# A change to a kernel

A Trainium2 kernel in raw Bass. Each change is traced through the code before it is run; then its result is given, and at the end why.

## The inputs

From the reference program:

~~~python
D_MODEL = 1024
BATCH = 1
SEQ = 512
DEPTH = 1
HEAD_DIM = 64
N_HEADS_SB = 8
N_HEADS_FOX = 8
D_SB = N_HEADS_SB * HEAD_DIM
D_FOX = N_HEADS_FOX * HEAD_DIM
D_FF = 2816
CONV_WIDTH = 3
Q_BLOCK = 128
LN_EPS = 1e-5
DEEPNORM_ALPHA = (2.0 * DEPTH) ** 0.25
DEEPNORM_BETA = (8.0 * DEPTH) ** -0.25
FORGET_BIAS_MEAN = 3.0
SPLIT_SIZES = (D_SB, D_SB, D_SB, D_FOX, D_FOX, D_FOX, N_HEADS_FOX, D_MODEL, D_MODEL)
SPLIT_POINTS = tuple(int(v) for v in np.cumsum(SPLIT_SIZES)[:-1])
N_IN = int(sum(SPLIT_SIZES))
kernel_name = 'hybrid_stickbreak_fox_convglu_deepnorm'
_drawn_inputs = setup_inputs
def setup_inputs(seed: int = 0) -> dict:
    key = jax.random.key(seed)
    ks = jax.random.split(key, 16)
    f32 = jnp.float32
    x = jax.random.normal(ks[0], (BATCH, SEQ, D_MODEL), f32)
    col_scale = np.ones((N_IN,), np.float32)
    bounds = (0,) + SPLIT_POINTS + (N_IN,)
    for idx in (2, 5):
        col_scale[bounds[idx]:bounds[idx + 1]] = DEEPNORM_BETA
    bias_offset = np.zeros((N_IN,), np.float32)
    bias_offset[bounds[6]:bounds[7]] = FORGET_BIAS_MEAN
    w_in = jax.random.normal(ks[1], (DEPTH, D_MODEL, N_IN), f32) * D_MODEL ** -0.5 * jnp.asarray(col_scale)
    b_in = 0.02 * jax.random.normal(ks[2], (DEPTH, N_IN), f32) + jnp.asarray(bias_offset)
    w_proj_sb = jax.random.normal(ks[3], (DEPTH, D_SB, D_MODEL), f32) * D_SB ** -0.5 * DEEPNORM_BETA
    w_proj_fox = jax.random.normal(ks[4], (DEPTH, D_FOX, D_MODEL), f32) * D_FOX ** -0.5 * DEEPNORM_BETA
    w_out = jax.random.normal(ks[5], (DEPTH, D_MODEL, D_MODEL), f32) * D_MODEL ** -0.5 * DEEPNORM_BETA
    ln1_g = 1.0 + 0.02 * jax.random.normal(ks[6], (DEPTH, D_MODEL), f32)
    ln1_b = 0.02 * jax.random.normal(ks[7], (DEPTH, D_MODEL), f32)
    w_up = jax.random.normal(ks[8], (DEPTH, D_MODEL, 2 * D_FF), f32) * D_MODEL ** -0.5
    w_conv = jax.random.normal(ks[9], (DEPTH, CONV_WIDTH, D_FF), f32) * CONV_WIDTH ** -0.5
    b_conv = 0.02 * jax.random.normal(ks[10], (DEPTH, D_FF), f32)
    w_down = jax.random.normal(ks[11], (DEPTH, D_FF, D_MODEL), f32) * D_FF ** -0.5 * DEEPNORM_BETA
    ln2_g = 1.0 + 0.02 * jax.random.normal(ks[12], (DEPTH, D_MODEL), f32)
    ln2_b = 0.02 * jax.random.normal(ks[13], (DEPTH, D_MODEL), f32)
    return {'x': x, 'w_in': w_in, 'b_in': b_in, 'w_proj_sb': w_proj_sb,
            'w_proj_fox': w_proj_fox, 'w_out': w_out, 'ln1_g': ln1_g, 'ln1_b': ln1_b,
            'w_up': w_up, 'w_conv': w_conv, 'b_conv': b_conv, 'w_down': w_down,
            'ln2_g': ln2_g, 'ln2_b': ln2_b}
def setup_inputs(seed=0):
    import zlib
    import numpy as np
    out = dict(_drawn_inputs(seed))
    spreads = {}
    factors = {'ln1_b': 2.741, 'b_conv': 8.0, 'ln2_g': 2.892, 'ln2_b': 2.747}
    for name, (base, spread) in spreads.items():
        noise = np.random.default_rng([zlib.crc32(name.encode()), seed]).standard_normal(out[name].shape)
        drawn = base * np.exp(spread * noise) if base else spread * noise
        out[name] = __import__('jax').numpy.asarray(drawn.astype(out[name].dtype))
    for name, factor in factors.items():
        out[name] = (out[name] * factor).astype(out[name].dtype)
    return out
~~~

## The kernel

This version passes the check below. Parts that the changes do not touch are left out, as marked.

~~~python
import concourse.bass as bass
from concourse import mybir
from contextlib import ExitStack
P = 128
D_MODEL = 1024
SEQ = 512
HEAD_DIM = 64
D_SB = 512
D_FOX = 512
N_FORGET = 8
D_FF = 2816
CONV_WIDTH = 3
LN_EPS = 1e-5
ALPHA = 2.0 ** 0.25
KB = D_MODEL // P
SB = SEQ // P
FB = D_FF // P
PAIRS = D_SB // P
HALVES = 2 * PAIRS
NG = 2 * KB
BIG = 1e30
N_F = KB
N_QK0 = N_F + 1
N_PAIR = N_QK0 + 4
N_LAST = N_PAIR + 8 * (PAIRS - 1)
N_MERGE = N_LAST + 4
N_UP = N_MERGE + 2 * KB
N_DOWN = N_UP + 2 * FB
N_BLOCKS = N_DOWN + FB
# ... lines 30 to 32 left out
COL_G = COL_QK + 4 * PAIRS
COL_F = COL_G + NG
COL_CW = COL_F + 1
COL_CB = COL_CW + CONV_WIDTH * FB
COL_SEL = COL_CB + FB
# ... lines 38 to 41 left out
FLAT = 1280
def layer(nc, xT, x_tok, w_stream, cols, rows, square, out):
# ... lines 44 to 46 left out
    K = 1024
# ... lines 48 to 56 left out
    xT_hi = at("xT_hi", [P, KB, SEQ], f32r, area_x)
    xT_lo = at("xT_lo", [P, KB, SEQ], f32r, area_x + 16 * K)
    mT_hi = at("mT_hi", [P, KB, SEQ], f32r, area_x)
    mT_lo = at("mT_lo", [P, KB, SEQ], f32r, area_x + 16 * K)
    a_hi = at("a_hi", [P, W_SLOTS, SEQ], f32r, area_x)
    a_lo = at("a_lo", [P, W_SLOTS, SEQ], f32r, area_x + 8 * K)
    oT_hi = at("oT_hi", [P, KB, SEQ], f32r, area_o)
    oT_lo = at("oT_lo", [P, KB, SEQ], f32r, area_o + 16 * K)
    x1T_hi = at("x1T_hi", [P, KB, SEQ], f32r, area_o)
    x1T_lo = at("x1T_lo", [P, KB, SEQ], f32r, area_o + 16 * K)
    xT_raw = at("xT_raw", [P, KB, SEQ], f32, area_g)
    f_e = at("f_e", [P, SEQ], f32, area_g + 16 * K)
    f_min = at("f_min", [P, SEQ], f32, area_g + 18 * K)
    f_log = at("f_log", [P, SEQ], f32, area_g + 20 * K)
    f_zero = at("f_zero", [P, SEQ], f32, area_g + 22 * K)
    f_cum = at("f_cum", [P, SEQ], f32, area_g + 24 * K)
    f_hi = at("f_hi", [P, SEQ], f32r, area_g + 26 * K)
    f_lo = at("f_lo", [P, SEQ], f32r, area_g + 28 * K)
    f_tmp = at("f_tmp", [P, SEQ], f32, area_g + 30 * K)
    g_all = at("g_all", [P, NG, SEQ], f32, area_g)
# ... lines 77 to 79 left out
    qk_hi = at("qk_hi", [P, 4, SEQ], f32r, area_a + 16 * K)
    qk_lo = at("qk_lo", [P, 4, SEQ], f32r, area_a + 24 * K)
    qk_t = at("qk_t", [P, 2, SEQ], f32, area_a + 32 * K)
# ... lines 83 to 85 left out
    sb_lo = at("sb_lo", [P, FLAT], f32r, area_a + 44 * K)
    sb_hi = at("sb_hi", [P, FLAT], f32r, area_a + 49 * K)
    fx_p = at("fx_p", [P, FLAT], f32, area_a + 54 * K)
    fx_hi = at("fx_hi", [P, FLAT], f32r, area_a + 54 * K)
    fx_lo = at("fx_lo", [P, FLAT], f32r, area_a + 59 * K)
    f_rhs = at("f_rhs", [P, SEQ], f32r, area_a + 64 * K)
    f_sel = at("f_sel", [P, SEQ], f32r, area_a + 66 * K)
# ... lines 93 to 96 left out
    mg_t = at("mg_t", [P, 2, SEQ], f32, area_a + 64 * K)
    aT = at("aT", [P, FB, SEQ], f32, area_a)
    conv = at("conv", [P, 2, SEQ], f32, area_a + 44 * K)
    gelu = at("gelu", [P, 2, SEQ], f32, area_a + 48 * K)
    f_lhs = at("f_lhs", [P, SEQ], f32, area_c)
# ... lines 102 to 108 left out
    q_bias = at("q_bias", [P, 4 * PAIRS], f32, small)
    fx_nmax = at("fx_nmax", [P, SB], f32, small + 64)
    fx_sum = at("fx_sum", [P, SB], f32, small + 96)
    fx_rec = at("fx_rec", [P, SB], f32, small + 128)
    bn_parts = at("bn_parts", [P, 2, 6], f32, small + 160)
    bn_mv = at("bn_mv", [P, 2], f32, small + 224)
    ln_var = at("ln_var", [P, 1], f32, small + 256)
    ln_log = at("ln_log", [P, 1], f32, small + 288)
    ln_r0 = at("ln_r0", [P, 1], f32, small + 320)
    ln_nt = at("ln_nt", [P, 1], f32, small + 352)
    ln_r = at("ln_r", [P, 1], f32, small + 384)
# ... lines 120 to 127 stand in the diff
            return ps[:, 512 * i:512 * (i + 1)]
        SB_PS, FX_PS = 0, 3 * 512
        def sem(name):
            return ctx.enter_context(nc.semaphore(name))
        raw_in = [sem(f"raw_in{i}") for i in range(W_SLOTS)]
        x_in = [sem(f"x_in{k}") for k in range(KB)]
        const_in, vb_in, row_in = sem("const_in"), sem("vb_in"), sem("row_in")
        tok_in = [sem(f"tok_in{s}") for s in range(SB)]
        stored = sem("stored")
        hi_ready, lo_ready = sem("hi_ready"), sem("lo_ready")
        block_done = sem("block_done")
        xhi_ready, xlo_ready = sem("xhi_ready"), sem("xlo_ready")
        const_ready = sem("const_ready")
        v_ready = sem("v_ready")
        f_absed, f_exped, f_lned = sem("f_absed"), sem("f_exped"), sem("f_lned")
        f_mined, f_logged, f_cumed = sem("f_mined"), sem("f_logged"), sem("f_cumed")
        f_split, f_lo_done, f_part, f_ready = sem("f_split"), sem("f_lo_done"), sem("f_part"), sem("f_ready")
        block_read = sem("block_read")
        qk_biased, qk_hi_done, qk_split = sem("qk_biased"), sem("qk_hi_done"), sem("qk_split")
        v_hi_done, v_split = sem("v_hi_done"), sem("v_split")
        sel_ready = sem("sel_ready")
        sb_scored, sb_summed, sb_mixed = sem("sb_scored"), sem("sb_summed"), sem("sb_mixed")
        sb_absed, sb_exped, sb_lned, sb_weighed = (sem("sb_absed"), sem("sb_exped"), sem("sb_lned"),
                                                   sem("sb_weighed"))
        sb_soft, sb_soft_hi, sb_soft_split = sem("sb_soft"), sem("sb_soft_hi"), sem("sb_soft_split")
        sb_w_hi, sb_w_split = sem("sb_w_hi"), sem("sb_w_split")
        fx_scored, fx_turned, fx_mixed = sem("fx_scored"), sem("fx_turned"), sem("fx_mixed")
        fx_maxed, fx_exped, fx_inverted, fx_normed = (sem("fx_maxed"), sem("fx_exped"), sem("fx_inverted"),
                                                      sem("fx_normed"))
        fx_w_hi, fx_w_split = sem("fx_w_hi"), sem("fx_w_split")
# ... lines 158 to 164 stand in the diff
                                                                sem("ln_halved"), sem("ln_scale"))
        ln_normed, ln_gained, ln_done = sem("ln_normed"), sem("ln_gained"), sem("ln_done")
        x1_turned, x1_hi_done, x1_split = sem("x1_turned"), sem("x1_hi_done"), sem("x1_split")
        cv_biased, cv_one, cv_done, gelu_done = sem("cv_biased"), sem("cv_one"), sem("cv_done"), sem("gelu_done")
        act_ready, a_hi_done, a_split = sem("act_ready"), sem("a_hi_done"), sem("a_split")
        USED_PAIRS = N_MERGE
# ... lines 171 to 176 stand in the diff
            def load(n, slot):
                sp.dma_start(w_raw[:, slot, :], w_stream[ds(n, 1), :, :].rearrange("o p c -> p (o c)")
                             if not isinstance(n, int) else w_stream[n, :, :]).then_inc(raw_in[slot], 16)
            def load_x(k):
                sp.dma_start(xT_raw[:, k, :], xT[k, :, :]).then_inc(x_in[k], 16)
            for k in range(W_SLOTS):
# ... lines 183 to 186 left out
            sp.dma_start(col[:], cols).then_inc(const_in, 16)
            sp.dma_start(ident[:], square[:, 0, :]).then_inc(const_in, 16)
            sp.dma_start(sq_raw[:], square).then_inc(const_in, 16)
            sp.dma_start(vb_row[:], rows[0, :].partition_broadcast(P)).then_inc(vb_in, 16)
            with sp.Fori(0, (N_LAST + 3 - W_SLOTS) // 4) as i:
                for j in range(4):
                    sp.wait_ge(block_done, 4 * i + (j + 1))
                    load(4 * i + (4 + j), j)
            for n in range(N_LAST + 3, N_MERGE + 3):
                sp.wait_ge(block_done, n - 3)
                load(n, n % 4)
            sp.wait_ge(block_done, N_MERGE)
            load(N_MERGE + 3, (N_MERGE + 3) % 4)
            with sp.Fori(0, 3) as i:
                for j in range(2):
                    sp.wait_ge(block_done, 2 * i + (USED_PAIRS + 1 + j))
                    load(4 * i + (N_MERGE + 4 + 2 * j), (N_MERGE + 2 * j) % 4)
                    sp.wait_ge(lo_ready, 4 * i + (N_MERGE + 2 + 2 * j))
                    load(4 * i + (N_MERGE + 5 + 2 * j), (N_MERGE + 1 + 2 * j) % 4)
            for j in range(2):
                sp.wait_ge(block_done, USED_MERGE - 1 + j)
# ... lines 208 to 214 stand in the diff
                    for r in range(4):
                        sp.dma_start(ln_rows[:, r, :], rows[1 + r, :].partition_broadcast(P)).then_inc(row_in, 16)
            with sp.Fori(0, (N_BLOCKS - N_UP - 4) // 4) as i:
                for j in range(4):
                    sp.wait_ge(block_done, 4 * i + (USED_MERGE + 1 + j))
                    load(4 * i + (N_UP + 4 + j), (N_UP + j) % 4)
            for n in range(N_UP + 4 + (N_BLOCKS - N_UP - 4) // 4 * 4, N_BLOCKS):
                sp.wait_ge(block_done, n - W_SLOTS - UP_LAG + 1)
                load(n, n % 4)
            for s in range(SB):
                sp.wait_ge(ln_done, SB + s + 1)
                sp.dma_start(out[P * s:P * (s + 1), :], x1[:, s, :]).then_inc(stored, 16)
            sp.wait_ge(stored, 16 * SB)
# ... lines 228 to 253 left out
        def _(act):
# ... lines 255 to 258 left out
            def arrived(n, slot, turn):
                act.wait_ge(raw_in[slot], turn * 16 + 16)
            def high(n, slot, turn, used):
                arrived(n, slot, turn)
# ... lines 263 to 282 left out
            def read_qk(pair, j, bank_, done, free):
                act.wait_ge(block_done, done)
                if free is not None:
                    act.wait_ge(qk_split, free)
                bias = (q_bias if j % 2 == 0 else col)[:, ds(pair * 4 + j, 1)]
                nc.scalar.activation(qk_t[:, j % 2, :], bank(bank_), ACT.Identity, bias=bias,
                                     scale=HEAD_DIM ** -0.5 if j % 2 == 0 else 1.0).then_inc(block_read, 1)
            act.wait_ge(const_ready, 1)
            for j in range(4):
                high_in_order(N_QK0 + j + 3)
                read_qk(0, j, 6 + j % 2, N_QK0 + j + 1, j - 1 if j >= 2 else None)
            def read_block(pair, place, blocks, n):
                kind, index, bank_ = blocks[place]
                if kind == "gate":
                    act.wait_ge(block_done, n + 1)
                    nc.scalar.activation(g_all[:, ds(index, 1), :].rearrange("p o c -> p (o c)"), bank(bank_),
                                         ACT.Identity, bias=col[:, ds(COL_G + index, 1)]).then_inc(block_read, 1)
                else:
                    read_qk(pair + 1, index, bank_, n + 1, (pair + 1) * 4 + (index - 1))
# ... lines 302 to 308 stand in the diff
                nc.scalar.activation(sb_t[:], sb_t[:], ACT.Exp, scale=-1.0).then_inc(sb_exped, 1)
                act.wait_ge(sb_exped, h + 1)
                nc.scalar.activation(sb_t[:], sb_t[:], ACT.Ln, bias=1.0).then_inc(sb_lned, 1)
# ... lines 312 to 318 stand in the diff
                    nc.scalar.activation(fx_p[:, off:off + width], ps[:, FX_PS + off:FX_PS + off + width], ACT.Exp,
                                         bias=fx_nmax[:, r:r + 1],
                                         accum_out=fx_sum[:, r:r + 1]).then_inc(fx_exped, 1)
                if 1 in blocks:
                    highs(1)
                    read_block(pair, 1, blocks, at_place[1])
                act.wait_ge(sb_summed, h + 1)
                nc.scalar.activation(sb_t[:], ps[:, SB_PS:SB_PS + FLAT], ACT.Exp).then_inc(sb_weighed, 1)
                if 2 in blocks:
                    highs(2)
                    read_block(pair, 2, blocks, at_place[2])
                act.wait_ge(fx_turned, h + 1)
                nc.scalar.activation(fx_hi[:], ps[:, FX_PS:FX_PS + FLAT], ACT.Copy).then_inc(fx_w_hi, 1)
                if 3 in blocks:
# ... lines 333 to 342 stand in the diff
                    def highs(place, n0=n0, e=e):
                        m = N_PAIR + 4 * e + place + 3
                        high(None, m % 4, pair * 2 + m // 4, pair * 8 + (m - 3))
                    half(pair, e, loop_blocks(pair)[e], n0, highs)
            for e in range(2):
                def highs(place, e=e):
                    n = N_LAST + 2 * e + (place // 2) + 3
                    if n <= N_MERGE:
# ... lines 351 to 358 stand in the diff
                        gate = g_all[:, ds(2 * i + (j + KB * b), 1), :].rearrange("p o c -> p (o c)")
                        nc.scalar.activation(gate, gate, ACT.Sigmoid).then_inc(gated, 1)
                    m = N_MERGE + 1 + 2 * j
                    arrived(None, m % 4, i + m // 4)
                    nc.scalar.activation(wout_hi[:, ds(2 * i + j, 1), :].rearrange("p o c -> p (o c)"),
                                         w_raw[:, m % 4, :], ACT.Copy).then_inc(hi_ready, 1)
# ... lines 365 to 383 left out
            x1_high(SB - 1)
            table(SET_GELU)
            with act.Fori(0, FB // 2) as i:
                for j in range(2):
                    f = 2 * i + j
                    for g in range(2):
# ... lines 390 to 396 stand in the diff
                                         ).then_inc(cv_biased, 1)
                    act.wait_ge(cv_done, f + 1)
# ... lines 399 to 405 stand in the diff
            a_high(0, 0)
            a_high(1, 1)
            for f in range(2):
                a_high(f + 2, f + 2)
                n = N_DOWN + f + 3
                high(n, n % 4, n // 4, n - W_SLOTS - UP_LAG + 1)
            with act.Fori(0, (FB - RESIDENT - 2) // 4) as i:
# ... lines 413 to 417 left out
            for f in range(FB - RESIDENT, FB):
                if f + 2 < FB:
# ... lines 420 to 426 left out
        def _(dve):
            def split_lo(out_lo, whole, part_hi):
                return nc.vector.tensor_tensor(out_lo, whole, plain(part_hi), ALU.subtract)
            for k in range(KB):
                dve.wait_ge(xhi_ready, k + 1)
                split_lo(xT_lo[:, k, :], xT_raw[:, k, :], xT_hi[:, k, :]).then_inc(xlo_ready, 1)
            dve.wait_ge(const_in, 48)
            nc.vector.tensor_scalar(q_bias[:], col[:, COL_QK:COL_QK + 4 * PAIRS], HEAD_DIM ** -0.5, None,
# ... lines 435 to 458 left out
            split_lo(f_lo[:], f_cum[:], f_hi[:]).then_inc(f_lo_done, 1)
            dve.wait_ge(f_lo_done, 1)
            for k, (side, c0) in enumerate(((f_rhs, COL_SEL), (f_lhs, COL_SEL + 3))):
                if k:
                    dve.wait_ge(f_ready, k)
                nc.vector.tensor_scalar(f_tmp[:], plain(f_lo[:]), col[:, c0 + 1:c0 + 2], col[:, c0 + 2:c0 + 3],
                                        ALU.mult, ALU.add).then_inc(f_part, 1)
                dve.wait_ge(f_part, k + 1)
# ... lines 467 to 491 stand in the diff
                        nc.vector.tensor_copy(v_hi[:, b, :, :], v_pair).then_inc(v_hi_done, 1)
                        dve.wait_ge(v_hi_done, pair * 2 + (b + 1))
                        split_lo(v_lo[:, b, :, :], v_pair, v_hi[:, b, :, :]).then_inc(v_split, 1)
                dve.wait_ge(sb_lned, h + 1)
                nc.vector.scalar_tensor_tensor(sb_t[:], ps[:, SB_PS:SB_PS + FLAT], 0.0, sb_t[:], ALU.max,
                                               ALU.add).then_inc(sb_soft, 1)
                dve.wait_ge(sb_soft, h + 1)
# ... lines 499 to 514 stand in the diff
                    off, width = FX_OFF[r], P * (r + 1)
# ... lines 516 to 532 stand in the diff
                    where = (rows_, ds(pair + PAIRS * b, 1))
                    last = split_lo(oT_lo[where].rearrange("p o c -> p (o c)"),
# ... lines 535 to 559 stand in the diff
                                                ALU.mult).then_inc(done, 1)
                    dve.wait_ge(mg_a, d + 1)
                    dve.wait_ge(mg_b, d + 1)
                    nc.vector.tensor_tensor(mg_t[:, 0, :], mg_t[:, 0, :], mg_t[:, 1, :], ALU.add).then_inc(mg_sum, 1)
                    dve.wait_ge(mg_sum, d + 1)
                    m_hi = mT_hi[:, ds(d, 1), :].rearrange("p o c -> p (o c)")
                    nc.vector.tensor_copy(m_hi, mg_t[:, 0, :]).then_inc(mg_hi, 1)
# ... lines 567 to 574 stand in the diff
                    nc.vector.scalar_tensor_tensor(part, part, ALPHA, bank(banks[half_]), ALU.mult,
                                                   ALU.add).then_inc(ln_added, 1)
                for half_ in range(2):
                    dve.wait_ge(ln_added, 2 * k + half_ + 1)
                    nc.vector.bn_stats(bn_parts[:, half_, :],
                                       x1[:, s, 512 * half_:512 * (half_ + 1)]).then_inc(ln_stated, 1)
# ... lines 581 to 599 left out
            def x1_low(s):
                for half_ in range(2):
                    dve.wait_ge(x1_hi_done, 2 * s + half_ + 1)
                    where = (slice(None), slice(4 * half_, 4 * half_ + 4), slice(P * s, P * (s + 1)))
                    split_lo(x1T_lo[where], bank(2 * s + half_).rearrange("p (k c) -> p k c", c=P),
                             x1T_hi[where]).then_inc(x1_split, 1)
            dve.wait_ge(row_in, 64)
            for s in range(SB):
                dve.wait_ge(tok_in[s], 16)
                dve.wait_ge(out_done, s + 1)
                layer_norm(s, s, (2 * s, 2 * s + 1), 0, 1)
                if s > 0:
# ... lines 612 to 618 stand in the diff
                    for t, (before, after) in ((1, (cv_biased, cv_one)), (2, (cv_one, cv_done))):
                        dve.wait_ge(before, f + 1)
                        nc.vector.scalar_tensor_tensor(
                            conv[:, j, t:SEQ], ps[:, 512 * 2 * j:512 * (2 * j + 1) - t],
                            col[:, ds(f * CONV_WIDTH + (COL_CW + CONV_WIDTH - 1 - t), 1)], conv[:, j, t:SEQ],
                            ALU.mult, ALU.add).then_inc(after, 1)
                    dve.wait_ge(gelu_done, f + 1)
# ... lines 626 to 633 stand in the diff
                         a_hi[:, slot, :]).then_inc(a_split, 1)
            for f in range(2):
                a_low(f, f)
            with dve.Fori(0, (FB - 2) // 4) as i:
                for j in range(4):
                    a_low(4 * i + (j + 2), (j + 2) % 4)
# ... lines 640 to 643 left out
        def _(pe):
# ... lines 645 to 652 left out
            def column_block(n, slot, bank_):
                weight_ready(n)
                for k in range(KB):
                    w = (slice(None), slot, slice(P * k, P * (k + 1)))
                    last = split_product(bank(bank_), w_hi[w], w_lo[w], xT_hi[:, k, :], xT_lo[:, k, :],
                                         k == 0, k == KB - 1)
                last.then_inc(block_done, 1)
# ... lines 660 to 667 left out
                last.then_inc(block_done, 1)
            pe.wait_ge(v_ready, 1)
            column_block(N_F, N_F % 4, 0)
            for j in range(4):
                if j < 2:
                    pe.wait_ge(v_ready, 2 + j)
# ... lines 674 to 681 stand in the diff
                    if place not in blocks:
                        return
# ... lines 684 to 712 stand in the diff
                    product(ps[:, o:o + width], f_sel[:, P * r:P * (r + 1)], f_rhs[:, 0:width], start=r > 0)
                for q_part, k_part in ((qk_hi, qk_hi), (qk_hi, qk_lo), (qk_lo, qk_hi)):
                    for r in (3, 2, 1, 0):
                        o, width = FX_PS + FX_OFF[r], P * (r + 1)
                        product(ps[:, o:o + width], q_part[hd, 2, P * r:P * (r + 1)], k_part[hd, 3, 0:width])
                for r in range(SB):
                    o = FX_PS + FX_OFF[r] + P * r
                    last = product(ps[:, o:o + P], ident_bf[:], mask_bf[:, 1, :])
                last.then_inc(fx_scored, 1)
                fill(1)
                pe.wait_ge(sb_soft_split, h + 1)
                for part in (sb_hi, sb_lo):
                    for r in range(SB):
                        o = SB_OFF[r]
                        product(ps[:, SB_PS + o:SB_PS + o + P * (SB - r)], neg_tri[:], part[:, o:o + P * (SB - r)])
                for part in (sb_hi, sb_lo):
                    for r in range(SB - 1):
                        for r2 in range(r + 1, SB):
                            o, o2, width = SB_OFF[r] + P * (r2 - r), SB_OFF[r2], P * (SB - r2)
# ... lines 732 to 738 stand in the diff
                        last = nc.tensor.transpose(ps[:, o:o + P], fx_p[:, FX_OFF[r] + P * c:FX_OFF[r] + P * (c + 1)],
                                                   ident[:])
# ... lines 741 to 749 stand in the diff
                        span = (slice(None), slice(o, o + P * (SB - r)))
# ... lines 751 to 769 stand in the diff
                                             oT_lo[:, k, :], k % PAIRS == 0, k % PAIRS == PAIRS - 1)
                    last.then_inc(block_done, 1)
            def turn(s):
                pe.wait_ge(ln_done, s + 1)
                for k in range(KB):
# ... lines 775 to 781 stand in the diff
                    for k in range(KB):
                        ms = (slice(None), k, slice(P * s, P * (s + 1)))
                        ws = (slice(None), k, slice(512 * half_, 512 * (half_ + 1)))
                        last = split_product(bank(2 * s + half_), mT_hi[ms], mT_lo[ms], wout_hi[ws], wout_lo[ws],
                                             k == 0, k == KB - 1)
                last.then_inc(out_done, 1)
                if s > 0:
                    turn(s - 1)
            turn(SB - 1)
# ... lines 791 to 797 stand in the diff
                        for k in range(KB):
                            w = (slice(None), m % 4, slice(P * k, P * (k + 1)))
                            last = split_product(bank(2 * j + g), w_hi[w], w_lo[w], x1T_hi[:, k, :],
                                                 x1T_lo[:, k, :], k == 0, k == KB - 1)
                        last.then_inc(block_done, 1)
            def down(s, f, slot_a, slot_w):
                for half_ in range(2):
                    as_ = (slice(None), slot_a, slice(P * s, P * (s + 1)))
                    ws = (slice(None), slot_w, slice(512 * half_, 512 * (half_ + 1)))
                    last = split_product(bank(DOWN_BANKS[s][half_]), a_hi[as_], a_lo[as_], w_hi[ws], w_lo[ws],
                                         isinstance(f, int) and f == 0, isinstance(f, int) and f == FB - 1)
                return last
            def down_block(f, slot_a, slot_w):
                pe.wait_ge(a_split, f + 1)
# ... lines 812 to 818 stand in the diff
                down_block(f, f, (N_DOWN + f) % 4)
            with pe.Fori(0, (FB - RESIDENT - 2) // 4) as i:
                for j in range(4):
                    down_block(4 * i + (j + 2), (j + 2) % 4, (N_DOWN + 2 + j) % 4)
            pe.wait_ge(a_split, FB)
            weight_ready(N_BLOCKS - 1)
            for s in range(SB):
                for f in range(FB - RESIDENT, FB):
# ... lines 827 to 832 left out
def loop_blocks(pair):
    gates = {pl: ("gate", pair * 4 + pl, 6 + pl % 2) for pl in range(4)}
    next_qk = {pl: ("qk", pl, 6 + pl % 2) for pl in range(4)}
    return gates, next_qk
LAST_BLOCKS = [{0: ("gate", NG - 4 + 2 * e, 6), 2: ("gate", NG - 3 + 2 * e, 7)} for e in range(2)]
def kernel(x, w_in, b_in, w_proj_sb, w_proj_fox, w_out, ln1_g, ln1_b, w_up, w_conv, b_conv, w_down, ln2_g, ln2_b):
# ... lines 839 to 852 left out
    qk = lambda p: [columns(w_in, c + P * p) for c in (q_sb, k_sb, q_fx, k_fx)]
    gate = lambda g: columns(w_in, g0 + P * g)
    stream += qk(0)
    for p in range(PAIRS - 1):
        stream += [gate(4 * p + j) for j in range(4)] + qk(p + 1)
# ... lines 858 to 860 left out
    for f in range(FB):
        stream += [columns(w_up, P * f), columns(w_up, D_FF + P * f)]
    stream += [w_down[P * f:P * (f + 1)] for f in range(FB)]
# ... lines 864 to 870 left out
    vectors = [b_in[c + P * p:c + P * (p + 1)] for p in range(PAIRS) for c in (q_sb, k_sb, q_fx, k_fx)]
    vectors += [b_in[g0 + P * g:g0 + P * (g + 1)] for g in range(NG)]
    vectors += [b_in[f0:f0 + N_FORGET][head_of]]
    vectors += [w_conv[t, P * f:P * (f + 1)] for f in range(FB) for t in range(CONV_WIDTH)]
    vectors += [b_conv[P * f:P * (f + 1)] for f in range(FB)]
# ... lines 876 to 881 left out
    arrays = {"xT_in": x2.T.reshape(KB, P, SEQ), "x_tok_in": x2, "w_stream_in": np.stack(stream), "cols_in": cols,
# ... lines 883 to 887 left out
    out = nc.dram_tensor("out_dram", (SEQ, D_MODEL), mybir.dt.float32, kind="ExternalOutput").ap()
    layer(nc, *args, out)
    result = run_bass_kernel_spmd(nc, [arrays], core_ids=[0])
    return result.results[0]["out_dram"].reshape(1, SEQ, D_MODEL)
~~~

## The check

Each version is built for the chip and then run in the instruction-level simulator with its race detector on. The run must end, and the outputs must be finite and agree with the reference within bounds. A version can fail by a data race, a semaphore race, a deadlock, NaN or inf, wrong values, a read of memory that it has not written, or a refusal by the build. The simulator fills memory that was never written with NaN and refuses most reads of bytes that still belong to an earlier tile.

## Change 1, to the kernel above

~~~diff
--- before.py
+++ after.py
@@ -120,8 +120,6 @@
     assert COL_MASK + N_FORGET == N_COLS and 4 * N_COLS <= 576
     def plain(ap):
         return ap.bitcast(f32)
-    def q(ap):
-        return ap
     with ExitStack() as ctx:
         ps = ctx.enter_context(nc.psum_tensor("ps", [P, 8 * 512], f32))
         def bank(i):
@@ -158,7 +156,6 @@
         o_hi_done, o_split = [sem("sb_o_hi"), sem("fx_o_hi")], [sem("sb_o_split"), sem("fx_o_split")]
         gated = sem("gated")
         mg_a, mg_b, mg_sum, mg_hi, merged = sem("mg_a"), sem("mg_b"), sem("mg_sum"), sem("mg_hi"), sem("merged")
-        merge_bank_free, up_bank_free = sem("merge_bank_free"), sem("up_bank_free")
         out_done = sem("out_done")
         ln_added, ln_stated, ln_aggred, ln_vared = sem("ln_added"), sem("ln_stated"), sem("ln_aggred"), sem("ln_vared")
         ln_logged, ln_rooted, ln_newton, ln_halved, ln_scale = (sem("ln_logged"), sem("ln_rooted"), sem("ln_newton"),
@@ -171,6 +168,9 @@
         USED_MERGE = USED_PAIRS + KB
         USED_UP = USED_MERGE + 2 * FB
         UP_LAG = N_UP - USED_MERGE
+        FREE = 1
+        FREE_MERGE = 4
+        FREE_ACT = 2
         block = ctx.enter_context(nc.Block())
         @block.sync
         def _(sp):
@@ -208,7 +208,7 @@
                 load(N_UP + 2 * j, (N_UP + 2 * j) % 4)
                 sp.wait_ge(lo_ready, N_UP - 2 + 2 * j)
                 load(N_UP + 1 + 2 * j, (N_UP + 1 + 2 * j) % 4)
-            sp.wait_ge(merged, KB)
+            sp.wait_ge(merged, KB + FREE_MERGE)
             for s in range(SB):
                 sp.dma_start(x1[:, s, :], x_tok[P * s:P * (s + 1), :]).then_inc(tok_in[s], 16)
                 if s == 0:
@@ -302,7 +302,7 @@
             def half(pair, e, blocks, n0, highs):
                 h = pair * 2 + e
                 at_place = {pl: n0 + k for k, pl in enumerate(sorted(blocks))}
-                act.wait_ge(sb_mixed, h)
+                act.wait_ge(sb_mixed, h + FREE)
                 act.wait_ge(sb_scored, h + 1)
                 nc.scalar.activation(sb_t[:], ps[:, SB_PS:SB_PS + FLAT], ACT.Abs).then_inc(sb_absed, 1)
                 act.wait_ge(sb_absed, h + 1)
@@ -312,7 +312,7 @@
                 if 0 in blocks:
                     highs(0)
                     read_block(pair, 0, blocks, at_place[0])
-                act.wait_ge(fx_mixed, h)
+                act.wait_ge(fx_mixed, h + FREE)
                 act.wait_ge(fx_maxed, h * SB + SB)
                 for r in range(SB):
                     off, width = FX_OFF[r], P * (r + 1)
@@ -333,10 +333,12 @@
                     highs(3)
                     read_block(pair, 3, blocks, at_place[3])
                 for b, mixed in ((0, sb_mixed), (1, fx_mixed)):
-                    act.wait_ge(mixed, h + 1)
+                    act.wait_ge(mixed, h + FREE + 1)
                     rows_ = slice(HEAD_DIM * e, HEAD_DIM * (e + 1))
                     nc.scalar.activation(oT_hi[rows_, ds(pair + PAIRS * b, 1), :].rearrange("p o c -> p (o c)"),
                                          ps[rows_, 512 * (6 + b):512 * (7 + b)], ACT.Copy).then_inc(o_hi_done[b], 1)
+            act.sem_inc(sb_weighed, FREE)
+            act.sem_inc(fx_exped, FREE * SB)
             with act.Fori(0, PAIRS - 1) as pair:
                 for e in range(2):
                     n0 = pair * 8 + (N_PAIR + 4 * e)
@@ -351,8 +353,8 @@
                         high_in_order(n)
                 half(PAIRS - 1, e, LAST_BLOCKS[e], N_LAST + 2 * e, highs)
             table(SET_SIGMOID)
-            act.wait_ge(sb_mixed, HALVES)
-            act.wait_ge(fx_mixed, HALVES)
+            act.wait_ge(sb_mixed, HALVES + FREE)
+            act.wait_ge(fx_mixed, HALVES + FREE)
             with act.Fori(0, KB // 2) as i:
                 for j in range(2):
                     for b in range(2):
@@ -390,7 +392,7 @@
                         m = N_UP + 2 * j + g + 3
                         high(None, m % 4, i + m // 4, 4 * i + (m - W_SLOTS - UP_LAG + 1))
                     act.wait_ge(block_done, 4 * i + (USED_MERGE + 2 * j + 1))
-                    act.wait_ge(up_bank_free, f + 1)
+                    act.wait_ge(act_ready, f + 1)
                     nc.scalar.activation(conv[:, j, :], bank(2 * j), ACT.Identity,
                                          bias=col[:, ds(COL_CB + f, 1)],
                                          scale=col[:, ds(f * CONV_WIDTH + (COL_CW + CONV_WIDTH - 1), 1)]
@@ -399,7 +401,7 @@
                     nc.scalar.activation(gelu[:, j, :], conv[:, j, :], ACT.Gelu).then_inc(gelu_done, 1)
             table(SET_LN_EXP)
             def a_high(f, slot):
-                act.wait_ge(act_ready, f + 1)
+                act.wait_ge(act_ready, f + (FREE_ACT + 1))
                 act.wait_ge(block_done, f + (USED_UP - W_SLOTS + 1))
                 nc.scalar.activation(a_hi[:, slot, :], aT[:, ds(f, 1), :].rearrange("p o c -> p (o c)"),
                                      ACT.Copy).then_inc(a_hi_done, 1)
@@ -467,25 +469,27 @@
                 nc.vector.scalar_tensor_tensor(side[:], plain(f_hi[:]), col[:, c0:c0 + 1], f_tmp[:], ALU.mult,
                                                ALU.add).then_inc(f_ready, 1)
             dve.wait_ge(f_ready, 2)
-            def split_qk(j, m):
-                dve.wait_ge(qk_hi_done, m)
-                dve.wait_ge(block_read, READ_OF_QK(m, j))
+            def split_qk(j, m, read):
+                dve.wait_ge(block_read, read)
                 nc.vector.tensor_copy(qk_hi[:, j, :], qk_t[:, j % 2, :]).then_inc(qk_hi_done, 1)
                 dve.wait_ge(qk_hi_done, m + 1)
                 split_lo(qk_lo[:, j, :], qk_t[:, j % 2, :], qk_hi[:, j, :]).then_inc(qk_split, 1)
-            def READ_OF_QK(m, j):
-                return m + 1 if isinstance(m, int) else read_of(m, j)
-            read_of = None
             for j in range(4):
-                split_qk(j, j)
-            def half(pair, e, qk, gate_reads):
+                split_qk(j, j, j + 1)
+            def split_next(pair, j):
+                if j < 2:
+                    dve.wait_ge(sb_scored, pair * 2 + 2)
+                else:
+                    dve.wait_ge(fx_scored, pair * 2 + (2 + FREE))
+                split_qk(j, pair * 4 + (4 + j), pair * 8 + (4 + 4 + j + 1))
+            def half(pair, e, qk):
                 h = pair * 2 + e
-                dve.wait_ge(fx_scored, h)
+                dve.wait_ge(fx_scored, h + FREE)
                 nc.vector.tensor_scalar(f_sel[:], f_lhs[:], col[:, ds(COL_MASK + h, 1)], None,
                                         ALU.mult).then_inc(sel_ready, 1)
                 if e == 0:
-                    dve.wait_ge(sb_mixed, h)
-                    dve.wait_ge(fx_mixed, h)
+                    dve.wait_ge(sb_mixed, h + FREE)
+                    dve.wait_ge(fx_mixed, h + FREE)
                     for b in range(2):
                         dve.wait_ge(v_ready, 2 * SB)
                         v_pair = v_all[:, :, ds(pair * P + D_SB * b, P)]
@@ -499,16 +503,16 @@
                 nc.vector.tensor_copy(sb_hi[:], sb_t[:]).then_inc(sb_soft_hi, 1)
                 dve.wait_ge(sb_soft_hi, h + 1)
                 split_lo(sb_lo[:], sb_t[:], sb_hi[:]).then_inc(sb_soft_split, 1)
-                dve.wait_ge(fx_scored, h + 1)
-                dve.wait_ge(fx_exped, h * SB)
+                dve.wait_ge(fx_scored, h + FREE + 1)
+                dve.wait_ge(fx_exped, h * SB + FREE * SB)
                 for r in range(SB):
                     off, width = FX_OFF[r], P * (r + 1)
                     nc.vector.tensor_reduce(fx_nmax[:, r:r + 1], ps[:, FX_PS + off:FX_PS + off + width], AX.X,
                                             ALU.max, negate=True).then_inc(fx_maxed, 1)
                 if qk:
-                    split_qk_at(pair, 0)
-                dve.wait_ge(fx_exped, h * SB + SB)
-                dve.wait_ge(fx_normed, h * SB)
+                    split_next(pair, 0)
+                dve.wait_ge(fx_exped, h * SB + (FREE + 1) * SB)
+                dve.wait_ge(fx_normed, h * SB + FREE * SB)
                 nc.vector.reciprocal(fx_rec[:], fx_sum[:]).then_inc(fx_inverted, 1)
                 dve.wait_ge(fx_inverted, h + 1)
                 for r in range(SB):
@@ -516,17 +520,17 @@
                     nc.vector.tensor_scalar(fx_p[:, off:off + width], fx_p[:, off:off + width],
                                             fx_rec[:, r:r + 1], None, ALU.mult).then_inc(fx_normed, 1)
                 if qk:
-                    split_qk_at(pair, 1)
-                dve.wait_ge(sb_weighed, h + 1)
+                    split_next(pair, 1)
+                dve.wait_ge(sb_weighed, h + FREE + 1)
                 nc.vector.tensor_copy(sb_hi[:], sb_t[:]).then_inc(sb_w_hi, 1)
                 dve.wait_ge(sb_w_hi, h + 1)
                 split_lo(sb_lo[:], sb_t[:], sb_hi[:]).then_inc(sb_w_split, 1)
                 if qk:
-                    split_qk_at(pair, 2)
+                    split_next(pair, 2)
                 dve.wait_ge(fx_w_hi, h + 1)
                 split_lo(fx_lo[:], ps[:, FX_PS:FX_PS + FLAT], fx_hi[:]).then_inc(fx_w_split, 1)
                 if qk:
-                    split_qk_at(pair, 3)
+                    split_next(pair, 3)
                 for b in range(2):
                     dve.wait_ge(o_hi_done[b], h + 1)
                     rows_ = slice(HEAD_DIM * e, HEAD_DIM * (e + 1))
@@ -535,25 +539,24 @@
                                     ps[rows_, 512 * (6 + b):512 * (7 + b)],
                                     oT_hi[where].rearrange("p o c -> p (o c)"))
                     last.then_inc(o_split[b], 1)
-            def split_qk_at(pair, j):
-                m = pair * 4 + (4 + j)
-                dve.wait_ge(block_read, pair * 8 + (4 + 4 + j + 1))
-                dve.wait_ge(sb_scored if j < 2 else fx_scored, pair * 2 + 2)
-                nc.vector.tensor_copy(qk_hi[:, j, :], qk_t[:, j % 2, :]).then_inc(qk_hi_done, 1)
-                dve.wait_ge(qk_hi_done, m + 1)
-                split_lo(qk_lo[:, j, :], qk_t[:, j % 2, :], qk_hi[:, j, :]).then_inc(qk_split, 1)
+            dve.sem_inc(fx_normed, FREE * SB)
+            dve.sem_inc(fx_w_split, FREE)
+            dve.sem_inc(o_split[0], FREE)
+            dve.sem_inc(o_split[1], FREE)
             with dve.Fori(0, PAIRS - 1) as pair:
                 for e in range(2):
-                    half(pair, e, e == 1, None)
+                    half(pair, e, e == 1)
             for e in range(2):
-                half(PAIRS - 1, e, False, None)
-            dve.wait_ge(o_split[1], HALVES)
-            nc.vector.memset(fx_rec[:], 0.0).then_inc(merge_bank_free, 4)
+                half(PAIRS - 1, e, False)
+            dve.wait_ge(o_split[0], HALVES + FREE)
+            dve.wait_ge(o_split[1], HALVES + FREE)
+            dve.sem_inc(merged, FREE_MERGE)
             with dve.Fori(0, 2) as i:
                 for j in range(4):
                     d = 4 * i + j
                     dve.wait_ge(block_done, d + (USED_PAIRS + 1))
                     dve.wait_ge(gated, d * 2 + 2)
+                    dve.wait_ge(merged, d + FREE_MERGE)
                     for b, done in ((0, mg_a), (1, mg_b)):
                         nc.vector.tensor_tensor(mg_t[:, b, :], bank(MERGE_BANKS[j] + b),
                                                 g_all[:, ds(d + KB * b, 1), :].rearrange("p o c -> p (o c)"),
@@ -567,8 +570,6 @@
                     dve.wait_ge(mg_hi, d + 1)
                     split_lo(mT_lo[:, ds(d, 1), :].rearrange("p o c -> p (o c)"), mg_t[:, 0, :],
                              m_hi).then_inc(merged, 1)
-                    dve.wait_ge(merged, d + 1)
-                    nc.vector.memset(fx_rec[:], 0.0).then_inc(merge_bank_free, 1)
             def layer_norm(s, k, banks, gain, shift):
                 for half_ in range(2):
                     part = x1[:, s, 512 * half_:512 * (half_ + 1)]
@@ -612,7 +613,7 @@
                     x1_low(s - 1)
             x1_low(SB - 1)
             dve.wait_ge(x1_split, 2 * SB)
-            nc.vector.memset(fx_rec[:], 0.0).then_inc(up_bank_free, 2)
+            dve.sem_inc(act_ready, FREE_ACT)
             with dve.Fori(0, FB // 2) as i:
                 for j in range(2):
                     f = 2 * i + j
@@ -626,8 +627,6 @@
                     dve.wait_ge(block_done, 4 * i + (USED_MERGE + 2 * j + 2))
                     nc.vector.tensor_tensor(aT[:, ds(f, 1), :].rearrange("p o c -> p (o c)"), bank(2 * j + 1),
                                             gelu[:, j, :], ALU.mult).then_inc(act_ready, 1)
-                    dve.wait_ge(act_ready, f + 1)
-                    nc.vector.memset(fx_rec[:], 0.0).then_inc(up_bank_free, 1)
             def a_low(f, slot):
                 dve.wait_ge(a_hi_done, f + 1)
                 split_lo(a_lo[:, slot, :], aT[:, ds(f, 1), :].rearrange("p o c -> p (o c)"),
@@ -674,8 +673,10 @@
                 else:
                     pe.wait_ge(block_read, j - 1)
                 column_block(N_QK0 + j, (N_QK0 + j) % 4, 6 + j % 2)
-            def half(pair, e, blocks, n0, b0):
+            def half(pair, e, blocks, turn, first):
                 h = pair * 2 + e
+                n0 = turn + first
+                b0 = turn + (first - N_QK0)
                 hd = slice(HEAD_DIM * e, HEAD_DIM * (e + 1))
                 order = sorted(blocks)
                 def fill(place):
@@ -684,29 +685,28 @@
                     k = order.index(place)
                     bank_ = blocks[place][2]
                     if k < 2:
-                        pe.wait_ge(o_split[bank_ - 6], h)
+                        pe.wait_ge(o_split[bank_ - 6], h + FREE)
                         pe.wait_ge(block_read, 3 + bank_ - 6)
                     else:
                         pe.wait_ge(block_read, b0 + (k - 1))
-                    m = FILL_SLOT0 + k
-                    column_block(n0 + k, m % 4, bank_)
+                    column_block(n0 + k, (first + k) % 4, bank_)
                 pe.wait_ge(qk_split, pair * 4 + 2)
-                pe.wait_ge(sb_weighed, h)
+                pe.wait_ge(sb_weighed, h + FREE)
                 pe.wait_ge(v_ready, 2 * SB)
                 pe.wait_ge(f_mined, 1)
                 pe.wait_ge(f_absed, 1)
-                for k_part, q_part, first in ((qk_hi, qk_hi, True), (qk_hi, qk_lo, False), (qk_lo, qk_hi, False)):
+                for k_part, q_part, opens in ((qk_hi, qk_hi, True), (qk_hi, qk_lo, False), (qk_lo, qk_hi, False)):
                     for r in (0, 1, 2, 3):
                         o = SB_PS + SB_OFF[r]
                         product(ps[:, o:o + P * (SB - r)], k_part[hd, 1, P * r:P * (r + 1)],
-                                q_part[hd, 0, P * r:SEQ], start=first and r < 3)
+                                q_part[hd, 0, P * r:SEQ], start=opens and r < 3)
                 for r in range(SB):
                     o = SB_PS + SB_OFF[r]
                     last = product(ps[:, o:o + P], ident_bf[:], mask_bf[:, 0, :])
                 last.then_inc(sb_scored, 1)
                 fill(0)
                 pe.wait_ge(qk_split, pair * 4 + 4)
-                pe.wait_ge(fx_w_split, h)
+                pe.wait_ge(fx_w_split, h + FREE)
                 pe.wait_ge(sel_ready, h + 1)
                 for r in (3, 2, 1, 0):
                     o, width = FX_PS + FX_OFF[r], P * (r + 1)
@@ -732,7 +732,7 @@
                             last = product(ps[:, SB_PS + o:SB_PS + o + width], neg_one[:], part[:, o2:o2 + width])
                 last.then_inc(sb_summed, 1)
                 fill(2)
-                pe.wait_ge(fx_normed, h * SB + SB)
+                pe.wait_ge(fx_normed, h * SB + (FREE + 1) * SB)
                 for r in range(SB):
                     for c in range(r + 1):
                         o = FX_PS + SB_OFF[c] + P * (r - c)
@@ -741,9 +741,9 @@
                 last.then_inc(fx_turned, 1)
                 fill(3)
                 pe.wait_ge(v_split, pair * 2 + 2)
-                for b, split, hi, lo, mixed in ((0, sb_w_split, sb_hi, sb_lo, sb_mixed),
-                                                (1, fx_w_split, fx_hi, fx_lo, fx_mixed)):
-                    pe.wait_ge(split, h + 1)
+                for b, split, ready, hi, lo, mixed in ((0, sb_w_split, h + 1, sb_hi, sb_lo, sb_mixed),
+                                                       (1, fx_w_split, h + FREE + 1, fx_hi, fx_lo, fx_mixed)):
+                    pe.wait_ge(split, ready)
                     pe.wait_ge(block_read, b0 + (len(order) - 1 + b))
                     for r in range(SB):
                         o = SB_OFF[r]
@@ -751,19 +751,20 @@
                         last = split_product(ps[:, 512 * (6 + b) + P * r:512 * (7 + b)], v_hi[:, b, r, :],
                                              v_lo[:, b, r, :], hi[span], lo[span], r == 0, r == SB - 1)
                     last.then_inc(mixed, 1)
+            pe.sem_inc(sb_mixed, FREE)
+            pe.sem_inc(fx_mixed, FREE)
+            pe.sem_inc(fx_scored, FREE)
             with pe.Fori(0, PAIRS - 1) as pair:
                 for e in range(2):
-                    FILL_SLOT0 = N_PAIR + 4 * e
-                    half(pair, e, loop_blocks(pair)[e], pair * 8 + (N_PAIR + 4 * e), pair * 8 + (4 + 4 * e))
+                    half(pair, e, loop_blocks(pair)[e], pair * 8, N_PAIR + 4 * e)
             for e in range(2):
-                FILL_SLOT0 = N_LAST + 2 * e
-                half(PAIRS - 1, e, LAST_BLOCKS[e], N_LAST + 2 * e, N_LAST - N_QK0 + 2 * e)
-            pe.wait_ge(o_split[0], HALVES)
-            pe.wait_ge(o_split[1], HALVES)
+                half(PAIRS - 1, e, LAST_BLOCKS[e], 0, N_LAST + 2 * e)
+            pe.wait_ge(o_split[0], HALVES + FREE)
+            pe.wait_ge(o_split[1], HALVES + FREE)
             with pe.Fori(0, 2) as i:
                 for j in range(4):
                     weight_ready(8 * i + (N_MERGE + 2 * j))
-                    pe.wait_ge(merge_bank_free, 4 * i + (j + 1))
+                    pe.wait_ge(merged, 4 * i + (j + 1))
                     for k in range(KB):
                         w = (slice(None), (N_MERGE + 2 * j) % 4, slice(P * k, P * (k + 1)))
                         last = split_product(bank(MERGE_BANKS[j] + k // PAIRS), w_hi[w], w_lo[w], oT_hi[:, k, :],
@@ -775,7 +776,7 @@
                     last = nc.tensor.transpose(bank(2 * s + k // 4)[:, P * (k % 4):P * (k % 4 + 1)],
                                                x1[:, s, P * k:P * (k + 1)], ident[:])
                 last.then_inc(x1_turned, 1)
-            pe.wait_ge(merged, KB)
+            pe.wait_ge(merged, KB + FREE_MERGE)
             weight_ready(N_UP - 1)
             for s in range(SB):
                 for half_ in range(2):
@@ -791,7 +792,7 @@
             pe.wait_ge(x1_split, 2 * SB)
             with pe.Fori(0, FB // 2) as i:
                 for j in range(2):
-                    pe.wait_ge(up_bank_free, 2 * i + (j + 1))
+                    pe.wait_ge(act_ready, 2 * i + (j + 1))
                     for g in range(2):
                         m = N_UP + 2 * j + g
                         weight_ready(4 * i + m)
@@ -812,7 +813,7 @@
                 weight_ready(f + N_DOWN)
                 for s in range(SB):
                     if isinstance(f, int) and f == 0 and s >= 2:
-                        pe.wait_ge(up_bank_free, FB - 2 + s + 1)
+                        pe.wait_ge(act_ready, FREE_ACT + FB - 2 + s - 1)
                     last = down(s, f, slot_a, slot_w)
                 last.then_inc(block_done, 1)
             for f in range(2):
~~~

### Trace

1. The diff's places, in order.
- `q(ap)` goes.
- Semaphores `merge_bank_free` and `up_bank_free` go; `FREE = 1`, `FREE_MERGE = 4`, `FREE_ACT = 2` arrive.
- SP: the `merged` wait before the `x1` loads becomes `KB + FREE_MERGE`.
- ACT half: `sb_mixed` and `fx_mixed` waits rise by 1; `sem_inc` on `sb_weighed` (1) and `fx_exped` (4); tail waits become `HALVES + FREE`.
- ACT up and down phases: `up_bank_free` becomes `act_ready`; `a_high` waits `f + 3`.
- DVE: `split_qk` is rewritten and `split_next` replaces `split_qk_at`; offsets on `fx_scored`, `sb_mixed`, `fx_mixed`, `fx_exped`, `fx_normed`, `sb_weighed`; `sem_inc` on `fx_normed` (4), `fx_w_split`, `o_split[0]`, `o_split[1]`, `merged` (4), `act_ready` (2); the `fx_rec` memsets go.
- PE: `half` takes `turn, first`; offsets on its waits; `sem_inc` on `sb_mixed`, `fx_mixed`, `fx_scored`; merge, up and down waits move to `merged` and `act_ready`.

2. `q`: no printed line calls `q(`. The bodies of `product` and `split_product` are among lines left out, so a use there cannot be checked. No printed line still names `merge_bank_free` or `up_bank_free`.

3. `sb_mixed`, HALVES = 8. PE adds 1 before the loop, and each half adds 1 at the last matmul of its b=0 mix. ACT at h=0 waits 1, met by the `sem_inc`; after the mix it waits 2. At h=4 it waits 5 and then 6; at h=7, 8 and then 9. The tail waits 9 = 8+1. Can the h=0 wait be met by anything else? The first mix needs `sb_w_split`, which needs ACT's later `sb_weighed`, so no. `fx_mixed` counts identically. DVE's `e == 0` waits `h + FREE` before rewriting `v_hi` mean h mixes are done, as needed.

4. `fx_scored`: PE adds 1 up front. DVE waits `h + 1` before writing `f_sel`: at h=0 only the `sem_inc`, at h=3 three score groups finished. The reduce waits `h + 2`, its own scores. `split_next` for j≥2 waits `pair*2 + 3`: for pair=0 that is both halves 0 and 1 scored, so `qk_hi[:, 2..3]` has no reader left. For j<2 it waits `sb_scored` at `pair*2 + 2`, and `sb_scored` received no offset. The mixed treatment is consistent.

5. `sb_weighed`: ACT adds 1. PE waits `h + 1` before overwriting SB_PS, DVE waits `h + 2` before copying `sb_t`; h=0 gives 1 and 2, h=7 gives 8 and 9, total 9. `fx_exped`: 4 up front, 4 per half. DVE's `h*4 + 4` guards `fx_nmax`, and `h*4 + 8` guards `fx_sum`; at h=7 it is 36 = 4+32. `fx_normed`: DVE adds 4, waits `h*4 + 4` before `fx_rec`; PE waits `h*4 + 8` before the transposes. Each count agrees.

6. `fx_w_split`: PE waits `h + 1` before FX_PS is rewritten, and the tuple's `ready` gives `h + FREE + 1` for b=1 but `h + 1` for b=0, whose `sb_w_split` has no added increment. `o_split[b]`: the fill waits `h + 1`; tail waits are 9 on PE and DVE, total 1+8 = 9.

7. Can the up-front increments deadlock? ACT's come after `read_qk` of j=0..3, which need PE's four column blocks and `qk_split` up to 2. DVE's come after `split_qk(3)`, which needs `block_read` 4. PE's four blocks wait only on `v_ready`, `weight_ready` and `block_read` up to 2, and precede every PE wait that needs the new increments. No cycle is visible; `weight_ready`'s body is left out but unchanged.

8. `split_qk`: the dropped `qk_hi_done >= m` was already implied, because the previous call waited for its own m. `read` is j+1 at first, as `READ_OF_QK` gave. In the loop m = `pair*4 + 4 + j`; pair=2, j=3 gives 15, wait 16 = 4+12, correct. `block_read` then is 16+8+4 = 28, as before. The order of its two waits is swapped; one engine needs both anyway.

9. PE `half`: n0 = `pair*8 + N_PAIR + 4e`, unchanged. b0 = `turn + first - N_QK0` = `pair*8 + 4 + 4e`, since N_PAIR = N_QK0+4. For the last pair: N_LAST+2e and N_LAST-N_QK0+2e, unchanged. Slot `(first + k) % 4` equals `FILL_SLOT0 + k`. Does the loop name `first` clobber the closure? That loop variable is now `opens`, and `start=opens and r < 3` uses it, so the `start` flags stay. The parameter `turn` hides the later function only inside `half`.

10. `merged`: DVE adds 4 after both `o_split` waits. PE merge d waits d+1: d=0..3 pass on the 4; d=4 needs 5, which is d=0 finished, the earlier user of `MERGE_BANKS[0]`; d=7 needs 8. Bank reads for d=0 finish before `mg_sum`, since `mg_a` and `mg_b` are waited. The removed end-of-trip wait protected `mg_t`; the new `dve.wait_ge(merged, d + 4)` stands before the next write of it: d=1 needs 5. SP and PE wait 12 = 4+8, the total.

11. Does this bite? Before `merged` jumps, DVE has passed explicit waits for `o_split` 9 and 9, which are attached to the final bank 6 and 7 reads; PE waits those itself. The FX reads are covered by `fx_w_split` before the mix, ACT's SB read by `sb_weighed`. Before `act_ready` jumps, DVE waits `x1_split` 8, and PE waits it too. The other `sem_inc`s stand for initial freedom, where the old threshold was 0, so they claim no completion.

12. `act_ready`: 2, then 1 per f. PE at f=2 waits 3: f=0's product has read bank 1 and, through the conv chain, bank 0. ACT's conv at f waits f+1, so conv slot j has been consumed by f-2. The dropped DVE wait is not needed for this reuse: ACT's `cv_biased` for f+2 follows `act_ready` f+3, so DVE cannot touch `conv[:, j]` sooner. `a_high(0)` needs 3, `a_high(21)` needs 24 = 2+22. Down s=2: 2+22-2+2-1 = 23; s=3: 24; the old values were 23 and 24.

13. Amounts above 1 at once: the old `.then_inc(merge_bank_free, 4)` did that on an instruction. Here `sem_inc` names its amount, and every threshold is a `wait_ge` on a count raised by a single engine, so a jump skips nothing.

14. Weighing: no printed count is off. The riskiest new access is PE overwriting merge and up banks on sequencer-raised counts; PE's own `o_split` and `x1_split` waits, then `merged` d+1 and `act_ready` f+1, close it. The remainder of doubt lies in left-out lines that might use `q` or a shifted semaphore. The forecast is a pass.

Verdict before the run: it passes the check (chance of passing: 88 in 100).

### Result

The version passed the check.

## Why change 1 passed

A near version failed with a data race:

~~~text
RaceCondition: Single-core race (core 0)
READ(w_lo_50) without proper synchronization with prior op WRITE(w_raw_49) that updates raw_in0 to 80, but this READ only waited on raw_in0 >= 64. The prior op is SDMA packets on HWDGE queue of SP (qSPDynamicHW) engines 0,1,2,3,4,5,6,7,8,9,10,11,12,13,14,15 (#28 on engine 0).
Prior Instruction I-149 :  SP DMACopy out=[dt.float32@w_raw_49_set:[[4096, 128], [1, 1024]], R64[SP_bcreg0_lo:SP_bcreg0_hi]] in=[dt.float32@w_stream_in_set:R[SP_tmp_147][[1024, 128], [1, 1024]], R64[SP_bcreg0_lo:SP_bcreg0_hi]] queue=qSPDynamicHW mode=Copy oob_is_err=True cce_op=AluOpType.bypass single_packet=False ant_dge_precooked=True  update:S[raw_in0]+=16
[cut]
~~~

From that version to this one:

~~~diff
--- before.py
+++ after.py
@@ -696,9 +696,9 @@
                 pe.wait_ge(f_mined, 1)
                 pe.wait_ge(f_absed, 1)
-                for k_part, q_part, first in ((qk_hi, qk_hi, True), (qk_hi, qk_lo, False), (qk_lo, qk_hi, False)):
+                for k_part, q_part, opens in ((qk_hi, qk_hi, True), (qk_hi, qk_lo, False), (qk_lo, qk_hi, False)):
                     for r in (0, 1, 2, 3):
                         o = SB_PS + SB_OFF[r]
                         product(ps[:, o:o + P * (SB - r)], k_part[hd, 1, P * r:P * (r + 1)],
-                                q_part[hd, 0, P * r:SEQ], start=first and r < 3)
+                                q_part[hd, 0, P * r:SEQ], start=opens and r < 3)
                 for r in range(SB):
                     o = SB_PS + SB_OFF[r]
~~~

The change passes because each up-front increment is matched by every threshold. The easiest place to break it is PE's `half`, which gains a parameter `first` that the nested `fill` reads late, in `column_block(n0 + k, (first + k) % 4, bank_)`.

In the near version the score loop also binds `first`. Its last tuple leaves False there before `fill(0)` runs. `n0` and `b0` were computed earlier and stay right, but the slot becomes `k % 4`. `N_PAIR` is 13, so block 13 belongs in slot 1 and was read from slot 0.

The message fits. Blocks 0, 4, 8 and 12 bring `raw_in0` to 64. The load of block 16 into slot 0 brings it to 80, and SP issues it once `block_done` reaches 13, that is, after blocks 0 to 12. Nothing orders that load against a slot 0 read for block 13. The message names a read of `w_lo` against a write of `w_raw`; that these share bytes is likely, as their placement is left out, and the reader is likely PE's first fill.

Renaming the loop variable to `opens` keeps `first` at `N_PAIR + 4 * e` or `N_LAST + 2 * e`. The deciding rule comes from the code: a Python closure sees the variable's latest binding. The older kernel was protected by the separate name `FILL_SLOT0`.

The trace in hindsight. The forecast was right. Step 9 decided it: it asked whether the loop name clobbers the closure and closed that with `opens`, the line the near version lacks. Its `(first + k) % 4` equality with `FILL_SLOT0 + k` holds modulo 4. The counts in steps 3 to 6, 8, 10 and 12 recount correctly, including 36 for `fx_exped`, 28 for `block_read`, 12 for `merged`, and 23 and 24 for `act_ready`.

Steps 2 and 7 leaned on left-out bodies: `product`, `split_product` and `weight_ready`. The pass settles step 2's doubt over `q` and step 7's deadlock question for this build and simulator. A chip run is not run.

To carry over. When a change gives a function a parameter that a nested helper reads late, check every loop variable in the enclosing function for the same name, and evaluate the helper's indices at the point of each call.
